# A change to a kernel

A Trainium2 kernel in Tile. Each change is traced through the code before it is run; then its result is given, and at the end why.

## The inputs

From the reference program:

~~~python
D_MODEL = 1024
BATCH = 1
SEQ = 1024
DEPTH = 2
GRID_W = 64
CTX_LEN = 256
HEAD_DIM = 64
GLA_HEADS = 4
NA_HEADS = 6
SWA_HEADS = 6
SWA_KV_HEADS = 2
GLA_W = GLA_HEADS * HEAD_DIM
NA_W = NA_HEADS * HEAD_DIM
SWA_W = SWA_HEADS * HEAD_DIM
SWA_KV_W = SWA_KV_HEADS * HEAD_DIM
MIX_WIDTH = GLA_W + NA_W + SWA_W
GLA_RANK = 16
GLA_TAU = 16.0
GLA_CHUNK = 64
NA_KH = 8
NA_KW = 16
NA_QW = 16
NA_CB = NA_KW + NA_QW
SWA_WINDOW = 128
SWA_BLOCK = 128
ROPE_THETA = 10000.0
NORM_EPS = 1e-6
D_FF = -(-8 * D_MODEL // (3 * 256)) * 256
IN_SPLITS = (GLA_W, GLA_W, GLA_W, GLA_W, GLA_RANK, GLA_RANK, NA_W, NA_W, NA_W, SWA_W, SWA_KV_W, SWA_KV_W)
IN_WIDTH = sum(IN_SPLITS)
kernel_name = 'hybrid_parallel_head_groups_dit'
_drawn_inputs = setup_inputs
def setup_inputs(seed: int = 0) -> dict:
    key = jax.random.key(seed)
    ks = jax.random.split(key, 24)
    f32 = jnp.float32
    D = D_MODEL
    def nrm(k, shape, s):
        return jax.random.normal(k, shape, f32) * s
    return {
        'x': nrm(ks[0], (BATCH, SEQ, D), 1.0),
        'c': nrm(ks[1], (BATCH, D), 1.0),
        'ctx': nrm(ks[2], (BATCH, CTX_LEN, D), 1.0),
        'c_ctx': nrm(ks[3], (D,), 1.0),
        'w_mod': nrm(ks[4], (DEPTH, D, 6 * D), 0.5 * D ** -0.5),
        'b_mod': nrm(ks[5], (DEPTH, 6 * D), 0.02),
        'norm_mix': 1.0 + nrm(ks[6], (DEPTH, D), 0.05),
        'norm_ffn': 1.0 + nrm(ks[7], (DEPTH, D), 0.05),
        'w_in': nrm(ks[8], (DEPTH, D, IN_WIDTH), D ** -0.5),
        'gla_wa2_f': nrm(ks[9], (DEPTH, GLA_RANK, GLA_W), GLA_RANK ** -0.5),
        'gla_ba_f': nrm(ks[10], (DEPTH, GLA_W), 0.5),
        'gla_wa2_b': nrm(ks[11], (DEPTH, GLA_RANK, GLA_W), GLA_RANK ** -0.5),
        'gla_ba_b': nrm(ks[12], (DEPTH, GLA_W), 0.5),
        'gla_norm': 1.0 + nrm(ks[13], (DEPTH, GLA_W), 0.05),
        'na_rpb': nrm(ks[14], (DEPTH, NA_HEADS, 2 * NA_KH - 1, 2 * NA_KW - 1), 0.1),
        'swa_sink': nrm(ks[15], (DEPTH, SWA_HEADS), 0.5),
        'w_out': nrm(ks[16], (DEPTH, MIX_WIDTH, D), MIX_WIDTH ** -0.5),
        'w_gate': nrm(ks[17], (DEPTH, D, D_FF), D ** -0.5),
        'w_up': nrm(ks[18], (DEPTH, D, D_FF), D ** -0.5),
        'w_down': nrm(ks[19], (DEPTH, D_FF, D), D_FF ** -0.5),
        'final_norm': 1.0 + nrm(ks[20], (D,), 0.05),
    }
def setup_inputs(seed=0):
    import zlib
    import numpy as np
    out = dict(_drawn_inputs(seed))
    spreads = {}
    factors = {'norm_mix': 3.772,
     'gla_wa2_f': 3.36,
     'gla_wa2_b': 3.295,
     'gla_norm': 7.884,
     'na_rpb': 8.0,
     'swa_sink': 8.0,
     'norm_ffn': 6.167}
    for name, (base, spread) in spreads.items():
        noise = np.random.default_rng([zlib.crc32(name.encode()), seed]).standard_normal(out[name].shape)
        drawn = base * np.exp(spread * noise) if base else spread * noise
        out[name] = jnp.asarray(drawn.astype(out[name].dtype))
    for name, factor in factors.items():
        out[name] = (out[name] * factor).astype(out[name].dtype)
    return out
~~~

## The kernel

This version passes the check below. Parts that the changes do not touch are left out, as marked.

~~~python
import math
from contextlib import ExitStack
import numpy as np
import concourse.bass as bass
import concourse.tile as tile
from concourse import mybir
from concourse.masks import make_identity
from concourse._compat import with_exitstack
F32 = mybir.dt.float32
F32R = mybir.dt.float32r
I32 = mybir.dt.int32
AF = mybir.ActivationFunctionType
# ... lines 13 to 17 left out
KD = 8
T = 1024
C = 256
N = T + C
DEPTH = 2
FF = 2816
NF = FF // 128
# ... lines 25 to 29 left out
def host_constants():
# ... lines 31 to 43 left out
    for half in range(2):
        for pi, (n, cs) in enumerate(((0, 0), (1, 8), (3, 32))):
            for r in range(8):
                rr = 8 * half + r
                r0 = min(max(rr - 4, 0), 8) - 4 * half
                for c in range(16):
                    cc = 16 * n + c
                    c0 = min(max(cc - 8, 0), 48) - cs
# ... lines 52 to 76 left out
def hybrid_layers(ctx: ExitStack, tc: tile.TileContext, A, K, out):
    nc = tc.nc
    V, S, G, PE, SY = nc.vector, nc.scalar, nc.gpsimd, nc.tensor, nc.sync
    cst = ctx.enter_context(tc.tile_pool(name="cst", bufs=1))
# ... lines 81 to 83 left out
    sm = ctx.enter_context(tc.tile_pool(name="sm", bufs=8))
    ps = ctx.enter_context(tc.tile_pool(name="ps", bufs=1, space=PSUM))
    dr = ctx.enter_context(tc.tile_pool(name="dr", bufs=1, space=DRAM))
    uid = [0]
    def nm(s):
        uid[0] += 1
        return f"{s}_{uid[0]}"
    def t_h(s, dt=F32R):
        return big.tile([128, N], dt, tag="h", name=nm(s), bufs=16)
    def t_s(s, dt=F32):
        return big.tile([128, N], dt, tag="s5", name=nm(s), bufs=9)
    def t_w2(s, shape=(128, 512), dt=F32):
        return wk.tile(list(shape), dt, tag="w2", name=nm(s), bufs=6)
    def t_ev(s):
        return wk.tile([128, 512], F32, tag="ev", name=nm(s), bufs=3)
    def t_rt(s):
        return wk.tile([128, 112], F32, tag="rt", name=nm(s), bufs=2)
    def t_p(s):
        return wk.tile([128, 640], F32, tag="p5", name=nm(s), bufs=4)
    def p_a(s):
        return ps.tile([128, 512], F32, tag="pa", name=nm(s), bufs=2)
    def p_b(s):
        return ps.tile([128, 512], F32, tag="pb", name=nm(s), bufs=3)
    def p_c(s):
        return ps.tile([128, 512], F32, tag="pc", name=nm(s), bufs=3)
# ... lines 109 to 112 left out
    def small(s, w=1):
        return sm.tile([128, w], F32, tag=f"s{w}", name=nm(s), bufs=7)
# ... lines 115 to 151 left out
    modT = [cst.tile([128, 2, 48], F32, name=f"modT{l}") for l in range(DEPTH)]
    av = [cst.tile([128, 2, 2, 8], F32, name=f"av{l}") for l in range(DEPTH)]
# ... lines 154 to 160 left out
    xmD = [dr.tile([128, T], F32, name=f"xmD{k}") for k in range(KD)]
    aD = [dr.tile([128, T], F32, name=f"aD{f}") for f in range(NF)]
# ... lines 163 to 171 left out
    def t_raw(name, shape, dt=F32):
        return wp.tile(shape, dt, tag="wr", name=nm(name), bufs=2)
    def run(gen):
        for _ in gen:
            pass
# ... lines 177 to 191 left out
    def split(raw, name, shape, engine=V):
# ... lines 193 to 197 left out
    def wcols(w, c0, engine=V):
# ... lines 199 to 201 left out
    def wtok(w, pieces, spare=()):
# ... lines 203 to 222 left out
    def modulation_first(l):
        acc = p_a("mod")
        for k in range(KD):
            ws = []
# ... lines 227 to 320 left out
    def square_sums(x, blks):
        ss = {}
        def add(k, blk):
# ... lines 324 to 335 left out
    def token_rstd(ss, n):
        pb = p_b("ssb")
# ... lines 338 to 342 left out
    def across(rq, n):
# ... lines 344 to 349 left out
        rs = t_w2("rs")
        S.activation(rs[:, :n], pr[:, :n], AF.Copy)
        return rs
    def modulate(l, which, x, rs, k, hh, hl, blk, pool):
        o, n = blk
        v = 1 if o == 1024 else 0
        a = av[l][:, which, v, k:k + 1]
        b = modT[l][:, v, 24 * which + k:24 * which + k + 1]
        hi, lo = hh[k][:, o:o + n], hl[k][:, o:o + n]
        t = t_ev("nt")[:, :n]
        if pool:
            G.tensor_tensor(t, x, rs, ALU.mult)
            S.activation(hi, t, AF.Identity, bias=b, scale=a)
            V.tensor_scalar(t, t, a, b, ALU.mult, ALU.add)
            V.tensor_tensor(lo, t, hi.bitcast(F32), ALU.subtract)
        else:
            V.scalar_tensor_tensor(t, x, a, rs, ALU.mult, ALU.mult)
            S.activation(hi, t, AF.Identity, bias=b)
            V.scalar_tensor_tensor(lo, t, b, hi.bitcast(F32), ALU.add, ALU.subtract)
    def block_rstd(ss, blk):
        rq = token_rstd(ss[blk[0]], blk[1])
        return lambda: across(rq, blk[1])
    def norm_block(l, which, x, rs, hh, hl, blk):
        o, n = blk
        for k in range(KD):
            modulate(l, which, x[k][:, o:o + n], rs[:, :n], k, hh, hl, blk, k % 2 == 1)
            yield
# ... lines 377 to 393 left out
        for d, (w2, b2) in enumerate((("gla_wa2_f", "gla_ba_f"), ("gla_wa2_b", "gla_ba_b"))):
# ... lines 395 to 422 left out
    def gla(l, hh, hl, ctx_out, before, given):
# ... lines 424 to 426 left out
        blks = (BC, B0, B1)
# ... lines 428 to 456 left out
        ws = wtok(w_in, ((512, 256), (1024, 32)))
# ... lines 458 to 500 left out
        def finish():
            fb = blks if ctx_out else blks[1:]
            pb = p_b("gms")
# ... lines 504 to 510 left out
            for p in range(2):
                c0, c1 = 20 * p, 20 * p + (20 if ctx_out else 16)
# ... lines 513 to 531 left out
    def gla_block(l, p, d, blk, visit, qT, kT, oT, vtile, st_in, full):
# ... lines 533 to 573 left out
        order = list(range(nch)) if d == 0 else list(range(nch - 1, -1, -1))
# ... lines 575 to 627 left out
    def store_parts(dst, src, o, n, scale, grid=False):
# ... lines 629 to 642 left out
    def swa_proj(l, hh, hl, ctx_out):
        w_in = A["w_in"][l]
        for g in range(2):
            ws = wtok(w_in, ((2208 + 192 * g, 192), (2592 + 64 * g, 64), (2720 + 64 * g, 64)), (2, 3) if g == 0 else ())
            for o, n in (BC, B0, B1):
                sts = []
                for j in range(n // 128):
                    t = o // 128 + j
                    pt = p_a("swp")
                    c0 = 0
                    if o == 1024 and not ctx_out:
                        c0 = 192
                    proj_tok(ws, hh, hl, t, pt[:, c0:320], c0, 320 - c0)
                    st = t_p("swst")
                    with tc.high_priority(600):
# ... lines 658 to 660 left out
                        if o < 1024:
# ... lines 662 to 670 left out
                            G.tensor_tensor(st[:, 0:256], st[:, 0:256], tm[:, 0:256], ALU.add)
                        else:
                            if c0:
                                G.memset(st[:, 128:192], 0.0)
                            V.tensor_copy(st[:, c0:256], pt[:, c0:256])
                    sts.append(st)
                    yield
                for i in range(1 if o == 1024 and not ctx_out else 0, 2):
                    tt = p_a("tab")
                    for j, st in enumerate(sts):
                        PE.transpose(tt[:, j * 128:(j + 1) * 128], st[:, 128 * i:128 * i + 128], ident)
                    with tc.high_priority(600):
                        store_parts(swD[l][2 * g + i], tt, o, n, qsc if i else -0.125)
    def nv_proj(l, hh, hl):
        w_in = A["w_in"][l]
        ws = wtok(w_in, ((1824, 384),), (3,))
        for t in range(10):
            pt = p_a("nvp")
            proj_tok(ws, hh, hl, t, pt, 0, 384)
            ev = t_ev("nvev")
            S.activation(ev[:, :384], pt[:, :384], AF.Copy)
            dst = vD[l][t * 128:(t + 1) * 128, :] if t < 8 else vcD[l][(t - 8) * 128:(t - 7) * 128, :]
            SY.dma_start(dst, ev[:, :384])
            yield
    def nqk_proj(l, hh, hl, ctx_out):
        w_in = A["w_in"][l]
        for p in range(3):
            for qk in range(2):
                w = wcols(w_in, 1056 + 384 * qk + 128 * p)
                for blk in (BC, B0, B1):
                    o, n = blk
                    if blk is BC and qk == 0 and not ctx_out:
                        continue
                    pt = p_a("nqk")
                    proj_T(w, hh, hl, blk, pt)
                    store_parts(naD[l][2 * p + qk], pt, o, n, 1.0 if qk else -0.125, qk == 0 and blk is not BC)
                    yield
# ... lines 708 to 718 left out
    def qk(dst, q, k, qs, ks):
        PE.matmul(dst, qs(q), ks(k[0]), start=True, stop=False)
        line[:] = [PE.matmul(dst, qs(q), ks(k[1]), start=False, stop=True)]
    def softmax_pair(nl, emit_loc, emit_ctx, bias, nsk, m, sums):
        sc = p_c("sc")
        pr = [t_p("P") if nsk is not None else wp.tile([128, 640], F32, tag="wx", name=nm("P"), bufs=8)
              for _ in range(2)]
# ... lines 726 to 728 left out
        for i in range(2 if nl else 0):
            sl.append(p_c("sl"))
            emit_loc(i, sl[i][:, 0:nl])
        for i in range(2):
            V.tensor_scalar(pr[i][:, nl:nl + 256], sc[:, i * 256:(i + 1) * 256], 1.0,
                            BIG if nsk is None else nsk[:, i:i + 1], ALU.mult, ALU.min, accum_out=m[:, i:i + 1])
            if nl:
                V.tensor_tensor_reduce(out=pr[i][:, 0:nl], in0=sl[i][:, 0:nl], in1=bias(i), scale=1.0,
                                       scalar=m[:, i:i + 1], op0=ALU.add, op1=ALU.min, accum_out=m[:, i:i + 1])
        for i in range(2):
            P = pr[i][:, 0:nl + 256]
            exps[:] = [S.activation(P, P, AF.Exp, bias=m[:, i:i + 1], scale=-1.0, accum_out=sums[:, i:i + 1])]
# ... lines 741 to 747 left out
    def turn_pair(pr, nck, banks):
        res = []
        for g, c in enumerate(range(0, nck, 2)):
            w = min(2, nck - c)
            tp = banks[g]("ptp")
            for cc in range(w):
                for i in range(2):
                    line[:] = [PE.transpose(tp[:, (cc * 2 + i) * 128:(cc * 2 + i + 1) * 128],
                                            pr[i][:, (c + cc) * 128:(c + cc + 1) * 128], ident)]
            pT = t_w2("pT")
# ... lines 758 to 761 left out
            res.append(pT)
        return res
    def pv_pair(pT, nck, vfun, op):
        for c in range(nck):
            for i in range(2):
                o = ((c % 2) * 2 + i) * 128
                line[:] = [PE.matmul(op[64 * i:64 * i + 64], vfun(i, c), pT[c // 2][:, o:o + 128],
                                     start=(c == 0), stop=(c == nck - 1), tile_position=(0, 64 * i))]
    def denominators(mins, sums, nt, nsk=None, grid=False):
        bc = t_w2("bc")
        n = 128 * nt
        rr = small("rr", 8)
        if nsk is not None:
            e = small("e", 8)
            V.tensor_tensor(e[:, :2 * nt].rearrange("p (j h) -> p j h", h=2),
                            mins[:, :2 * nt].rearrange("p (j h) -> p j h", h=2),
                            nsk.unsqueeze(1).to_broadcast([128, nt, 2]), ALU.subtract)
            S.activation(e[:, :2 * nt], e[:, :2 * nt], AF.Exp)
            V.tensor_tensor(sums[:, :2 * nt], sums[:, :2 * nt], e[:, :2 * nt], ALU.add)
        V.reciprocal(rr[:, :2 * nt], sums[:, :2 * nt])
        V.tensor_copy(bc[:, :n].rearrange("p (j c) -> p j c", c=64),
                      rr[:, :2 * nt].unsqueeze(2).to_broadcast([128, 2 * nt, 64]))
        rt = p_b("rrt")
        for j in range(nt):
            PE.transpose(rt[:, 128 * j:128 * j + 128], bc[:, 128 * j:128 * j + 128], ident)
        ys = t_w2("ys")
        dst, den = ys[:, :n], rt[:, :n]
        if grid:
            dst = dst.rearrange("p (r n c) -> p r n c", n=4, c=16)
            den = den.rearrange("p (n r c) -> p r n c", r=8, c=16)
        S.activation(dst, den, AF.Copy)
        return ys
    def normalised(ys, op, nt, grid=False):
        n = 128 * nt
        dst, num = ys[:, :n], op[:, :n]
        if grid:
            dst = dst.rearrange("p (r n c) -> p r n c", n=4, c=16)
            num = num.rearrange("p (n r c) -> p r n c", r=8, c=16)
        V.tensor_tensor(dst, dst, num, ALU.mult)
    def pipeline(tiles):
        late = []
        def step(scores=None):
            if scores is None or len(late) == 2:
                turns, values = late.pop(0)
# ... lines 806 to 811 left out
        for scores, turns, values in tiles:
            step(scores)
            late.append((turns, values))
            yield
        while late:
            step()
    def swa_mix(l, ctx_out):
        nn = N if ctx_out else T
        vsw = t_s("vsw")
        SY.dma_start(vsw.rearrange("p (t e) -> p t e", e=128), vswD[l].rearrange("(t p) e -> p t e", p=128))
        ks = [make_k(swD[l][2 * g + 1], 64, t_s) for g in range(2)]
        def tile(pair, qs, nsk, b, i, jt, nt, box):
            lo, hi = (max(i - 1, 0), min(i + 2, 8)) if i < 8 else (0, 0)
            m0 = 128 * (lo - i + 1) if i < 8 else 0
            cks = list(range(lo, hi)) + [8, 9]
            nl = 128 * (hi - lo)
            def qsl(x):
                return x[:, i * 128:(i + 1) * 128]
            def scores():
                if jt == 0:
                    box["m"], box["sums"] = small("m", 8), small("sums", 8)
                box[jt] = softmax_pair(
                    nl,
                    lambda a, dst: qk(dst, qs[a], ks[pair[a][0]], qsl, lambda x: x[:, lo * 128:hi * 128]),
                    lambda a, dst: qk(dst, qs[a], ks[pair[a][0]], qsl, lambda x: x[:, T:N]),
                    lambda a: swam[:, m0:m0 + nl], nsk,
                    box["m"][:, 2 * jt:2 * jt + 2], box["sums"][:, 2 * jt:2 * jt + 2])
            def vf(a, c):
                o = cks[c] * 128 + 64 * pair[a][0]
                return vsw[:, o:o + 64]
            def turns():
                box[jt] = turn_pair(box[jt], len(cks), (p_b, p_b, p_b))
                if jt == nt - 1:
                    box["ys"] = denominators(box["m"], box["sums"], nt, nsk)
            def values():
                if jt == 0:
                    box["op"] = p_b("swo")
                op = box["op"]
                pv_pair(box[jt], len(cks), vf, op[:, 128 * jt:128 * jt + 128])
                if jt == nt - 1:
                    ys = box["ys"]
                    normalised(ys, op, nt)
                    for a in range(2):
                        r0 = 640 + 64 * (3 * pair[a][0] + pair[a][1])
                        G.dma_start(yD[l][b][r0:r0 + 64, :], ys[64 * a:64 * a + 64, :128 * nt])
            return scores, turns, values
        def tiles():
            for pair in (((0, 0), (0, 1)), ((1, 0), (1, 1)), ((0, 2), (1, 2))):
                qs = [make_q(swD[l][2 * g + j // 2], 64 * (j % 2), nn, t_s) for g, j in pair]
                h0, h1 = [3 * g + j for g, j in pair]
                nsk = rev(nsink[l], h0, [[h1 - h0, 2]])
                for b, grp in enumerate(((0, 1, 2, 3), (4, 5, 6, 7), (8, 9))[:3 if ctx_out else 2]):
                    box = {}
                    for jt, i in enumerate(grp):
                        yield tile(pair, qs, nsk, b, i, jt, len(grp), box)
# ... lines 867 to 870 left out
    def na_mix(l, ctx_out):
        nn = N if ctx_out else T
        vctx = t_s("vctx")
        SY.dma_start(vctx[:, 0:768].rearrange("p (t e) -> p t e", e=384), vcD[l].rearrange("(t p) e -> p t e", p=128))
        def tile(p, qs, ks, half, n, nt, gms, vw, box):
            ctx_tile = half == 2
            def qsl(x):
                o = T + 128 * n if ctx_tile else (4 * half + n) * 128
                return x[:, o:o + 128]
            def ksl(x):
                return x[:, 0:T].rearrange("p (r c) -> p r c", c=64)[:, 4 * half:4 * half + 12, CS[n]:CS[n] + 32]
            def scores():
                if n == 0:
                    box["m"], box["sums"] = small("m", 8), small("sums", 8)
                box[n] = softmax_pair(
                    0 if ctx_tile else 384,
                    lambda j, dst: qk(dst, qs[j], ks[j], qsl, ksl),
                    lambda j, dst: qk(dst, qs[j], ks[j], qsl, lambda x: x[:, T:N]),
                    lambda j: gms[j][:, PAT[n] * 384:(PAT[n] + 1) * 384],
                    None, box["m"][:, 2 * n:2 * n + 2], box["sums"][:, 2 * n:2 * n + 2])
            def vf(a, c):
                if c < 3 and not ctx_tile:
                    o = ((n % 2) * 4 + half + c) * 128 + 64 * a
                    return vw[n // 2][:, o:o + 64]
                o = (c if ctx_tile else c - 3) * 384 + 128 * p + 64 * a
                return vctx[:, o:o + 64]
            def turns():
                box[n] = turn_pair(box[n], 2 if ctx_tile else 5, (p_a, p_a, p_b))
                if n == nt - 1:
                    box["ys"] = denominators(box["m"], box["sums"], nt, grid=not ctx_tile)
            def values():
                if n == 0:
                    box["op"] = p_b("nao")
                op = box["op"]
                pv_pair(box[n], 2 if ctx_tile else 5, vf, op[:, n * 128:(n + 1) * 128])
                if n == nt - 1:
                    normalised(box["ys"], op, nt, grid=not ctx_tile)
                    G.dma_start(yD[l][half][256 + 128 * p:384 + 128 * p, :], box["ys"][:, :128 * nt])
            return scores, turns, values
        def tiles():
            for p in range(3):
# ... lines 912 to 919 left out
                if ctx_out:
                    box = {}
                    for n in range(2):
                        yield tile(p, qs, ks, 2, n, 2, None, vw, box)
                gts = []
                for i in range(2):
                    gt = t_raw("gt", [128, 16, 48])
                    h = 2 * p + i
                    t = rpD[l]
                    for r in range(8):
                        src = bass.AP(tensor=t.tensor, offset=t.offset + h * RP_H * RP_W + r * RP_W,
                                      ap=[[1, 16], [RP_W, 16], [1, 48]])
                        SY.dma_start(gt[16 * r:16 * r + 16], src)
                    gts.append(gt)
                for half in range(2):
                    gms = []
                    for i in range(2):
                        gm = t_s("gm")
                        SY.dma_start(gm[:, 0:1152], K["nam"][half])
                        a0 = 4 - 4 * half
                        for pi in range(3):
                            v = gm[:, pi * 384:(pi + 1) * 384].rearrange("p (a b) -> p a b", b=32)
                            G.tensor_tensor(v, v, rev(gts[i], (15 - a0) * 48 + 47 - PCOL[pi], [[-48, 12], [-1, 32]]),
                                            ALU.add)
                        gms.append(gm)
                    box = {}
                    for n in range(4):
                        yield tile(p, qs, ks, half, n, 4, gms, vw, box)
        return pipeline(tiles())
    def out_proj(l, blks):
        yh, yl = [t_h("yh") for _ in range(KD)], [t_h("yl") for _ in range(KD)]
        x = [t_s("x") for _ in range(KD)]
        nn = N if len(blks) == 3 else T
        for k in range(KD):
            SY.dma_start(x[k][:, :nn], xD[l][:, k, :nn])
        ss, add = square_sums(x, blks)
        with tc.issue_after(exps[0].ins):
            S.preload_act_table(AF.Silu)
        def part(grp):
            for o, n in grp:
                for k in range(KD):
                    r = t_w2("yr")
                    SY.dma_start(r[:, :n], yD[l][blkidx[o]][128 * k:128 * k + 128, :])
                    S.activation(yh[k][:, o:o + n], r[:, :n], AF.Copy)
                    V.tensor_tensor(yl[k][:, o:o + n], r[:, :n], yh[k][:, o:o + n].bitcast(F32), ALU.subtract)
            for m in range(KD):
                w = wcols(A["w_out"][l], 128 * m)
                for o, n in grp:
                    pt = either(p_a, p_c, "op")
                    proj_T(w, yh, yl, (o, n), pt)
                    v = 1 if o == 1024 else 0
                    V.scalar_tensor_tensor(x[m][:, o:o + n], pt[:, :n], modT[l][:, v, 16 + m:17 + m],
                                           x[m][:, o:o + n], ALU.mult, ALU.add)
# ... lines 973 to 989 stand in the diff
            wg = wcols(A["w_gate"][l], 128 * f)
            wu = wcols(A["w_up"][l], 128 * f)
            r = t_raw("wd", [128, D])
            SY.dma_start(r, A["w_down"][l, 128 * f:128 * f + 128, :])
            wd = split(r, "wd", [128, D])
            for o, n in blks if f < NF - 1 else last:
                pg = p_a("pg")
                proj_T(wg, hh, hl, (o, n), pg)
                pu = p_a("pu")
                proj_T(wu, hh, hl, (o, n), pu)
                a = t_w2("a")
                S.activation(a[:, :n], pg[:, :n], AF.Silu)
                V.tensor_tensor(a[:, :n], a[:, :n], pu[:, :n], ALU.mult)
                ah, al = t_w2("ah", dt=F32R), t_w2("al", dt=F32R)
                S.activation(ah[:, :n], a[:, :n], AF.Copy)
                V.tensor_tensor(al[:, :n], a[:, :n], ah[:, :n].bitcast(F32), ALU.subtract)
                yield (f, (o, n), None)
                v = 1 if o == 1024 else 0
                for m in range(KD):
                    pd = either(p_b, p_c, "pd")
                    for i, (w, b) in enumerate(((wd[0], ah), (wd[0], al), (wd[1], ah))):
                        PE.matmul(pd[:, :n], w[:, m * 128:(m + 1) * 128], b[:, :n], start=(i == 0), stop=(i == 2))
                    V.scalar_tensor_tensor(x[m][:, o:o + n], pd[:, :n], modT[l][:, v, 40 + m:41 + m],
                                           x[m][:, o:o + n], ALU.mult, ALU.add)
                    if f == NF - 1 and last is blks:
                        add(m, (o, n))
                yield (f, (o, n), ss)
    def t_x(s, dt=F32R):
        return wp.tile([128, 2, 512], dt, tag="wx", name=nm(s), bufs=8)
# ... lines 1019 to 1086 stand in the diff
                G.tensor_tensor(s3, a11, a21, ALU.subtract)
                yield made(s3)
                G.tensor_tensor(s2, s1, a11, ALU.subtract)
                yield made(s2)
                G.tensor_tensor(s3, a12, s2, ALU.subtract)
                yield made(s3)
                yield made(a22)
        feed = weights()
# ... lines 1095 to 1148 stand in the diff
            t = (t_h if f < 16 else t_s)("ha", F32R)
            r = t_w2("ar")
            SY.dma_start(r, aD[f][:, o:o + 512])
            hs.append([t[:, 0:512], t[:, 512:1024]])
            halve(hs[f], r)
        x = []
        for m in range(KD):
            pt = either(p_a, p_b, "pd")
            for f0 in range(0, NF, KD):
                nf = min(KD, NF - f0)
                r = t_raw("wr", [128, KD, 128])
                SY.dma_start(r[:, 0:nf], A["w_down"][l][128 * f0:128 * (f0 + nf), 128 * m:128 * m + 128]
                             .rearrange("(k p) f -> p k f", p=128))
                wh, wl = split(r[:, 0:nf], "wd", [128, nf, 128])
                for f in range(f0, f0 + nf):
                    for q, (w, b) in enumerate(((wh, 0), (wh, 1), (wl, 0))):
                        PE.matmul(pt, w[:, f - f0, :], hs[f][b], start=(f == 0 and q == 0),
                                  stop=(f == NF - 1 and q == 2))
            if m % 2 == 0:
                xm = t_s("xm") if m < 4 else t_p("xm")
                xm2 = xm[:, 512:1024] if m < 4 else t_p("xm")[:, 0:512]
                xm = xm[:, 0:512]
            else:
                xm = xm2
            SY.dma_start(xm, xmD[m][:, o:o + 512])
            V.scalar_tensor_tensor(xm, pt, modT[l][:, 0, 40 + m:41 + m], xm, ALU.mult, ALU.add)
            x.append(xm)
            yield
        for t0 in range(0, 512, 128):
            final_block(x, gain, (t0, 128), o)
            yield
    def final_block(x, gain, blk, base=0):
        for t0 in range(blk[0], blk[0] + blk[1], 128):
            tp = [p_b("ft"), p_c("ft")]
            sq = small("fs", 8)
            fr = sq[:, 2:3]
            for i in range(2):
                for k in range(4):
                    PE.transpose(tp[i][:, k * 128:(k + 1) * 128], x[4 * i + k][:, t0:t0 + 128], ident)
                S.activation(t_ev("fj"), tp[i], AF.Square, accum_out=sq[:, i:i + 1])
            V.tensor_tensor(fr, sq[:, 0:1], sq[:, 1:2], ALU.add)
            inverse_root(fr, fr, 1.0 / D, 1)
            fo = wp.tile([128, D], F32, tag="wx", name=nm("fo"), bufs=8)
            for i in range(2):
                V.scalar_tensor_tensor(fo[:, 512 * i:512 * i + 512], tp[i], fr, gain[:, 512 * i:512 * i + 512],
                                       ALU.mult, ALU.mult)
            SY.dma_start(out[0, base + t0:base + t0 + 128, :], fo)
    def first_load(blk):
# ... lines 1197 to 1200 left out
        for j in range(nt):
            r = t_s("xr")[:, :D]
            t0 = o + j * 128
            src = A["x"][0, t0:t0 + 128, :] if o < T else A["ctx"][0, t0 - T:t0 - T + 128, :]
            SY.dma_start(r, src)
            S.activation(t_w2("junk", (128, D), mybir.dt.bfloat16), r, AF.Square, accum_out=sq[:, j:j + 1])
            raws.append(r)
        inverse_root(sq[:, :nt], sq[:, :nt], 1.0 / D, nt)
        return raws, across(sq, n)
    def first_turn(blk, raws, k, dst):
        n = blk[1]
        tp = p_b("xt")
        for j in range(n // 128):
            PE.transpose(tp[:, j * 128:(j + 1) * 128], raws[j][:, k * 128:(k + 1) * 128], ident)
        S.activation(dst, tp[:, :n], AF.Copy)
        SY.dma_start(xD[0][:, k, blk[0]:blk[0] + n], dst)
        return tp[:, :n]
    ctx_raws, ctx_rs = first_load(BC)
    ctx_x = [t_s("xc") for _ in range(2)]
    def ctx_part(k):
        return ctx_x[k // 4][:, (k % 4) * C:(k % 4 + 1) * C]
    for k in range(KD):
        first_turn(BC, ctx_raws, k, ctx_part(k))
    modulation_first(0)
    for l in range(DEPTH):
        ctx_out = l < DEPTH - 1
        blks = (BC, B0, B1) if ctx_out else (B0, B1)
        if l == 0:
            hh, hl = [t_h("hh") for _ in range(KD)], [t_h("hl") for _ in range(KD)]
            def first_context():
                for k in range(KD):
                    modulate(0, 0, ctx_part(k), ctx_rs[:, :C], k, hh, hl, BC, k % 2 == 1)
            held = {}
            def first_fetch(blk):
                held[blk] = first_load(blk)
            def first_norm(blk):
                raws, rs = held[blk]
                for k in range(KD):
                    xt = first_turn(blk, raws, k, t_p("xe")[:, :blk[1]])
                    modulate(0, 0, xt, rs[:, :blk[1]], k, hh, hl, blk, False)
            given = [wcols(A["w_in"][0], c0, e) for c0, e in ((256, G), (0, G))]
            first_context()
            first_fetch(B0)
            before = {(B0[0], 0): [lambda: first_norm(B0)], (B0[0], 1): [lambda: first_fetch(B1)],
                      (B1[0], 0): [lambda: first_norm(B1)], (B1[0], 1): [load_constants, lambda: prep(0)]}
        else:
            for k in range(KD):
                SY.dma_start(xD[l][:, k, :T], x[k][:, :T])
            given = ()
            before = {(B1[0], 0): pending, (B1[0], 1): [lambda: prep(1)]}
        chain, finish = gla(l, hh, hl, ctx_out, before, given)
        rest = modulation(l, 4, 12, lambda: t_raw("wm", [128, 1024]), p_a) if l == 0 else iter(())
        proj = seq(swa_proj(l, hh, hl, ctx_out), nv_proj(l, hh, hl), nqk_proj(l, hh, hl, ctx_out))
        proj = merge(proj, rest, 2, 1)
# ... lines 1255 to 1263 stand in the diff
                run(down_block(l, o, gain))
            pending = []
            continue
        ahead = iter(())
        if ctx_out:
            ahead = seq(iter((None,) * 12), modulation_aside(l + 1, 0, 12, t_p("mpart"), lambda: halves(t_s("macc")),
                                                             lambda: t_s("sel")[:, 0:512]))
        last = blks if ctx_out else (B0, (512, 256), (768, 256))
        if not ctx_out:
            gain = t_s("gain")[:, 0:D]
            SY.dma_start(gain, A["final_norm"].rearrange("(o d) -> o d", o=1).broadcast_to([128, D]))
        pending = []
        for step in merge(ffn(l, x, hh, hl, blks, last), ahead, 3, 2):
            if step is None:
                continue
            f, blk, ss = step
            if ss is None:
                if f == 0 and blk == blks[-2]:
                    last_norm()
                if f == NF - 1:
                    for job in pending:
                        job()
                continue
            if f == NF - 1 and not ctx_out:
                pending = [lambda blk=blk: final_block(x, gain, blk)]
            if f == NF - 1 and ctx_out:
                rs = block_rstd(ss, blk)
                pending = [lambda m=l + 1, rs=rs, blk=blk: run(norm_block(m, 0, x, rs(), hh, hl, blk))]
    for job in pending:
        job()
_INS = ['x', 'c', 'ctx', 'c_ctx', 'w_mod', 'b_mod', 'norm_mix', 'norm_ffn', 'w_in', 'gla_wa2_f', 'gla_ba_f',
        'gla_wa2_b', 'gla_ba_b', 'gla_norm', 'na_rpb', 'swa_sink', 'w_out', 'w_gate', 'w_up', 'w_down', 'final_norm']
_OUTS = [((1, 1024, 1024), 'float32')]
def kernel(**inputs):
    import numpy as _np
    import concourse.bacc as _bacc
    import concourse.tile as _tile
    from concourse import mybir as _mybir
    from concourse.bass_utils import run_bass_kernel_spmd as _run
    nc = _bacc.Bacc("TRN2", target_bir_lowering=False, num_devices=1)
    arrays, ins, consts = {}, {}, {}
    for name in _INS:
        a = _np.ascontiguousarray(inputs[name])
        arrays[f"in_{name}_dram"] = a
        ins[name] = nc.dram_tensor(f"in_{name}_dram", a.shape, _mybir.dt.from_np(a.dtype), kind="ExternalInput").ap()
    for name, a in host_constants().items():
        arrays[f"in_const_{name}_dram"] = a
        consts[name] = nc.dram_tensor(f"in_const_{name}_dram", a.shape, _mybir.dt.from_np(a.dtype),
                                      kind="ExternalInput").ap()
    outs = []
    for i, (shape, dtype) in enumerate(_OUTS):
        dt = _mybir.dt.from_np(_np.dtype(dtype))
        outs.append(nc.dram_tensor(f"out_{i}_dram", shape, dt, kind="ExternalOutput").ap())
# ... lines 1317 to 1321 left out
~~~

## The check

Each version is built for the chip and then run in the instruction-level simulator with its race detector on. The run must end, and the outputs must be finite and agree with the reference within bounds. A version can fail by a data race, a semaphore race, a deadlock, NaN or inf, wrong values, a read of memory that it has not written, or a refusal by the build. The simulator fills memory that was never written with NaN and refuses most reads of bytes that still belong to an earlier tile. Tile gives a tile its slot at its first write; tiles of one tag take their slots in the order in which the code first writes them, while other ready work may be reordered; a deadlock over slots is found when the kernel is built.

## Change 1, to the kernel above

~~~diff
--- before.py
+++ after.py
@@ -973,17 +973,33 @@
                     add(m, (o, n))
                 yield
         run(part(blks[:-1]))
-        scales = []
         def norms():
             for blk in blks[:-1]:
                 rs = block_rstd(ss, blk)
                 yield
-                scales.append(rs())
-                yield from norm_block(l, 1, x, scales[-1], yh, yl, blk)
+                r = rs()
+                for k in range(KD):
+                    xv, pool = x[k][:, blk[0]:blk[0] + blk[1]], k % 2 == 1
+                    if len(blks) == 2:
+                        SY.dma_start(xmD[k][:, blk[0]:blk[0] + blk[1]], xv)
+                        scaled(l, xv, r, k, yh, yl, blk)
+                    else:
+                        modulate(l, 1, xv, r[:, :blk[1]], k, yh, yl, blk, pool)
+                    yield
         run(merge(part(blks[-1:]), norms(), 1, 2))
-        rs = block_rstd(ss, blks[-1])()
-        scales.append(rs)
-        return x, yh, yl, lambda: run(norm_block(l, 1, x, rs, yh, yl, blks[-1])), scales[-2:]
+        rs = block_rstd(ss, blks[-1])
+        if len(blks) == 2:
+            return x, yh, yl, rs
+        rs = rs()
+        return x, yh, yl, lambda: run(norm_block(l, 1, x, rs, yh, yl, blks[-1]))
+    def scaled(l, xv, rs, k, hh, hl, blk):
+        o, n = blk
+        b = modT[l][:, 0, 24 + k:25 + k]
+        V.scalar_tensor_tensor(xv, xv, av[l][:, 1, 0, k:k + 1], rs[:, :n], ALU.mult, ALU.mult)
+        parts(xv, b, (hh[k][:, o:o + n], hl[k][:, o:o + n]))
+    def parts(v, b, dst):
+        S.activation(dst[0], v, AF.Identity, bias=b)
+        V.scalar_tensor_tensor(dst[1], v, b, dst[0].bitcast(F32), ALU.add, ALU.subtract)
     def ffn(l, x, hh, hl, blks, last):
         ss, add = square_sums(x, blks)
         for f in range(NF):
@@ -1019,68 +1035,82 @@
     def halve(dst, v):
         S.activation(dst[0], v, AF.Copy)
         V.tensor_tensor(dst[1], v, dst[0].bitcast(F32), ALU.subtract)
-    def token_sums(l, x, scales, yh, yl):
-        def part(t, o):
-            return [t[i][:, o:o + 512] for i in range(2)]
-        ops = {w: [None] * 4 for w in ("b11", "b21", "b22", "t1", "t2", "t3", "t4")}
-        a, b = av[l][:, 1, 0], modT[l][:, 0, 24:32]
-        for k in range(KD):
-            SY.dma_start(xmD[k], x[k][:, 0:T])
-        extra = [0]
-        def room(s):
-            extra[0] += 1
-            if extra[0] in (1, 2, 4):
-                t = t_x(s)
-                return [t[:, 0], t[:, 1]]
-            return part2(t_s(s, F32R))
-        def part2(t):
-            return [t[:, 0:512], t[:, 512:1024]]
+    def token_sums(l, x, yh, yl, rs, ops):
+        def half(t, j):
+            return t[:, 512 * j:512 * j + 512]
+        def whole(t):
+            v = t.rearrange("p a b -> p (a b)") if len(t.shape) == 3 else t
+            return [half(v, 0), half(v, 1)]
+        db = sm.tile([128, 4], F32, tag="db", name=nm("db"), bufs=1)
+        V.tensor_tensor(db, modT[l][:, 0, 28:32], modT[l][:, 0, 24:28], ALU.subtract)
+        r = rs()
+        a = av[l][:, 1, 0]
+        def scale(kk):
+            xv = half(x[kk], 1)
+            V.scalar_tensor_tensor(xv, xv, a[:, kk:kk + 1], r, ALU.mult, ALU.mult)
         for k in range(4):
-            u = {}
-            for i, kk in ((1, k), (2, k + 4)):
-                for j in (2, 1):
-                    t = t_w2("u")
-                    V.scalar_tensor_tensor(t, x[kk][:, 512 * (j - 1):512 * j], a[:, kk:kk + 1], scales[j - 1],
-                                           ALU.mult, ALU.mult)
-                    S.activation(t, t, AF.Identity, bias=b[:, kk:kk + 1])
-                    u[i, j] = t
-            ops["b11"][k] = part((yh[k], yl[k]), 0)
-            ops["b21"][k] = part((yh[k + 4], yl[k + 4]), 0)
-            ops["b22"][k] = part((yh[k + 4], yl[k + 4]), 512)
-            ops["t1"][k] = part((yh[k], yl[k]), 512)
-            V.tensor_tensor(u[1, 1], u[1, 2], u[1, 1], ALU.subtract)
-            halve(ops["t1"][k], u[1, 1])
-            G.tensor_tensor(u[1, 2], u[2, 2], u[1, 2], ALU.subtract)
-            ops["t3"][k] = room("t3")
-            halve(ops["t3"][k], u[1, 2])
-            halve(ops["b22"][k], u[2, 2])
-            V.tensor_tensor(u[2, 2], u[2, 2], u[1, 1], ALU.subtract)
-            ops["t2"][k] = room("t2")
-            halve(ops["t2"][k], u[2, 2])
-            G.tensor_tensor(u[2, 1], u[2, 1], u[2, 2], ALU.subtract)
-            ops["t4"][k] = room("t4")
-            halve(ops["t4"][k], u[2, 1])
-        return ops
-    def gates_seven(l, ops):
+            scale(k)
+            v11, v12 = half(x[k], 0), half(x[k], 1)
+            V.tensor_tensor(v11, v12, v11, ALU.subtract)
+            ops["t1"][k] = [half(yh[k], 1), half(yl[k], 1)]
+            halve(ops["t1"][k], v11)
+        yield
+        for k in range(4):
+            scale(k + 4)
+            b2 = modT[l][:, 0, 28 + k:29 + k]
+            t1, v12, v21, v22 = half(x[k], 0), half(x[k], 1), half(x[k + 4], 0), half(x[k + 4], 1)
+            ops["b22"][k] = [half(yh[k + 4], 1), half(yl[k + 4], 1)]
+            ops["t3"][k] = whole(t_s("t3", F32R)) if k != 1 else whole(t_x("t3"))
+            ops["t4"][k] = whole(t_s("t4", F32R)) if k != 0 else whole(t_x("t4"))
+            G.tensor_tensor(t1, v22, t1, ALU.subtract)
+            G.tensor_tensor(v12, v22, v12, ALU.subtract)
+            G.tensor_tensor(v21, v21, t1, ALU.subtract)
+            parts(v12, db[:, k:k + 1], ops["t3"][k])
+            if k == 0:
+                ops["t2"][k] = whole(t_x("t2"))
+            elif k == 1:
+                ops["t2"][k] = whole(t_s("t2", F32R))
+            else:
+                j = 2 * (k - 2)
+                ops["t2"][k] = [[t[j][:, T:N], t[j + 1][:, T:N]] for t in (yh, yl)]
+            if k < 2:
+                parts(t1, b2, ops["t2"][k])
+            else:
+                for i in range(2):
+                    parts(t1[:, 256 * i:256 * i + 256], b2, [d[i] for d in ops["t2"][k]])
+            parts(v22, b2, ops["b22"][k])
+            halve(ops["t4"][k], v21)
+            yield
+    def gates_seven(l, x, yh, yl, rs):
         order = ("b11", "b21", "t1", "t3", "t2", "b22", "t4")
         jobs = [(f, w) for f in range(0, NF, 2) for w in ("w_gate", "w_up")]
+        early = 4
+        ops = {w: [None] * 4 for w in order}
+        for k in range(4):
+            ops["b11"][k] = [yh[k][:, 0:512], yl[k][:, 0:512]]
+            ops["b21"][k] = [yh[k + 4][:, 0:512], yl[k + 4][:, 0:512]]
+        def load(f, name, i):
+            t = t_raw("wr", [128, KD, 128])
+            c0 = 128 * (f + i)
+            SY.dma_start(t, A[name][l][:, c0:c0 + 128].rearrange("(k p) f -> p k f", p=128))
+            tv = t.rearrange("p k f -> p (k f)")
+            return tv[:, 0:512], tv[:, 512:1024]
+        def made(v):
+            t = t_x("ws")
+            dst = [t[:, 0], t[:, 1]]
+            halve(dst, v)
+            return dst
         def weights():
-            for f, name in jobs:
-                r = []
-                for i in range(2):
-                    t = t_raw("wr", [128, KD, 128])
-                    c0 = 128 * (f + i)
-                    SY.dma_start(t, A[name][l][:, c0:c0 + 128].rearrange("(k p) f -> p k f", p=128))
-                    tv = t.rearrange("p k f -> p (k f)")
-                    r.append((tv[:, 0:512], tv[:, 512:1024]))
-                (a11, a12), (a21, a22) = r
-                def made(v):
-                    t = t_x("ws")
-                    dst = [t[:, 0], t[:, 1]]
-                    halve(dst, v)
-                    return dst
+            for f, name in jobs[:early]:
+                a11, a12 = load(f, name, 0)
                 yield made(a11)
                 yield made(a12)
+            for j, (f, name) in enumerate(jobs):
+                a11, a12 = load(f, name, 0)
+                a21, a22 = load(f, name, 1)
+                if j >= early:
+                    yield made(a11)
+                    yield made(a12)
                 s1, s2, s3 = t_w2("s1"), t_w2("s2"), t_w2("s3")
                 G.tensor_tensor(s1, a21, a22, ALU.add)
                 yield made(s1)
@@ -1095,54 +1125,76 @@
         ready = [next(feed) for _ in range(3)]
         def product(i, bank, start):
             w, b = ready.pop(0), ops[order[i]]
-            n = next(feed, None)
-            if n is not None:
-                ready.append(n)
+            new = next(feed, None)
+            if new is not None:
+                ready.append(new)
             for k in range(4):
                 wv = [t.rearrange("p (k f) -> p k f", f=128)[:, k] for t in w]
                 for q, (p, m) in enumerate(((0, 0), (0, 1), (1, 0))):
-                    PE.matmul(bank, wv[p], b[k][m], start=(start and k == 0 and q == 0), stop=(k == 3 and q == 2),
-                              skip_group_check=not start)
-        gates = None
-        for j, (f, name) in enumerate(jobs):
-            up = name == "w_up"
-            pa, pb, pc, pd = p_a("q1"), p_b("q2"), p_c("q5"), (p_b if j % 2 else p_c)("q7")
-            c = [t_p("gs")[:, 0:512] for _ in range(4)] if not up else [None] * 4
-            def result(i):
-                if up:
-                    c[i] = t_ev("us")
-                return c[i]
-            def done(i):
-                if not up:
-                    S.activation(c[i], c[i], AF.Silu)
-                    return
-                G.tensor_tensor(c[i], c[i], gates[i], ALU.mult)
-                SY.dma_start(aD[f + i // 2][:, 512 * (i % 2):512 * (i % 2) + 512], c[i])
-            product(0, pa, True)
+                    pieces = b[k][m] if isinstance(b[k][m], list) else [b[k][m]]
+                    n = 512 // len(pieces)
+                    for c, v in enumerate(pieces):
+                        PE.matmul(bank[:, n * c:n * c + n], wv[p], v, start=(start and k == 0 and q == 0),
+                                  stop=(k == 3 and q == 2), skip_group_check=not start)
+        gates = {}
+        def result(j, i):
+            c = t_ev("us") if j % 2 else t_p("gs")[:, 0:512]
+            gates[j, i] = c
+            return c
+        def done(j, i):
+            c, f = gates[j, i], jobs[j][0]
+            if j % 2 == 0:
+                S.activation(c, c, AF.Silu)
+                return
+            G.tensor_tensor(c, c, gates.pop((j - 1, i)), ALU.mult)
+            SY.dma_start(aD[f + i // 2][:, 512 * (i % 2):512 * (i % 2) + 512], c)
+            gates.pop((j, i))
+        def first_sum(j, pa, pb):
             p1 = t_w2("p1")
             S.activation(p1, pa, AF.Copy)
+            V.tensor_tensor(result(j, 0), p1, pb, ALU.add)
+            done(j, 0)
+        def first_products(j, pa, pb):
+            product(0, pa, True)
             product(1, pb, True)
-            V.tensor_tensor(result(0), p1, pb, ALU.add)
-            done(0)
+            return pa, pb
+        sums = token_sums(l, x, yh, yl, rs, ops)
+        held = {}
+        for j in range(2):
+            held[j] = first_products(j, p_a("q1"), p_b("q2"))
+            first_sum(j, *held[j])
+            if j == 0:
+                next(sums)
+        held[2] = first_products(2, p_c("q1"), p_b("q2"))
+        next(sums)
+        held[3] = first_products(3, p_b("q1"), p_b("q2"))
+        run(sums)
+        for j in range(len(jobs)):
+            if j < early:
+                pa, pb = held.pop(j)
+            else:
+                pa, pb = first_products(j, p_a("q1"), p_b("q2"))
+            if j not in (0, 1):
+                first_sum(j, pa, pb)
+            pc, pd = p_c("q5"), (p_b if j % 2 and j >= early else p_c)("q7")
             product(2, pc, True)
             p5 = t_w2("p5")
             S.activation(p5, pc, AF.Copy)
             product(3, pd, True)
-            c22 = result(3)
+            c22 = result(j, 3)
             S.activation(c22, pd, AF.Copy)
             product(4, pa, False)
             u2 = t_w2("u2")
             S.activation(u2, pa, AF.Copy)
             G.tensor_tensor(p5, p5, u2, ALU.add)
             G.tensor_tensor(c22, c22, p5, ALU.add)
-            done(3)
+            done(j, 3)
             product(5, pc, False)
-            V.tensor_tensor(result(1), u2, pc, ALU.add)
-            done(1)
+            V.tensor_tensor(result(j, 1), u2, pc, ALU.add)
+            done(j, 1)
             product(6, pd, False)
-            V.tensor_tensor(result(2), u2, pd, ALU.add)
-            done(2)
-            gates = c
+            V.tensor_tensor(result(j, 2), u2, pd, ALU.add)
+            done(j, 2)
     def down_block(l, o, gain):
         hs = []
         for f in range(NF):
@@ -1255,9 +1307,9 @@
         run(merge(chain(), proj, 1, 1, False))
         run(merge(seq(finish(), swa_mix(l, ctx_out)), proj, 1, 1))
         run(na_mix(l, ctx_out))
-        x, hh, hl, last_norm, scales = out_proj(l, blks)
+        x, hh, hl, last_norm = out_proj(l, blks)
         if not ctx_out:
-            gates_seven(l, token_sums(l, x, scales, hh, hl))
+            gates_seven(l, x, hh, hl, last_norm)
             gain = t_s("gain")[:, 0:D]
             SY.dma_start(gain, A["final_norm"].rearrange("(o d) -> o d", o=1).broadcast_to([128, D]))
             for o in (0, 512):
~~~

### Trace

1. Hunks in order.
- out_proj tail: for `len(blks) == 2` the B0 columns of `x[k]` go to `xmD[k]`, then `scaled` overwrites them; the B1 `rs` closure is returned unevaluated. `scales` disappears.
- `scaled` and `parts` are new: in-place scaling of x, then a hi/lo split with bias.
- token_sums becomes a generator. Its `SY.dma_start(xmD[k], x[k][:, 0:T])` is removed. It works in place on x and uses tags s5 and wx, a new `db`, and columns T:N of yh and yl.
- gates_seven: four early jobs hold PSUM in pa, pb and pc; `weights` is reordered; `product` accepts split operands.
- Layer loop: the call signature changes.

2. First hunk with real numbers. In the last layer `ctx_out` is False, so `blks = (B0, B1)`, with B0 = (0, 512) and B1 = (512, 512). `for blk in blks[:-1]` runs once, with B0. For k = 0..7, `SY.dma_start(xmD[k][:, blk[0]:blk[0] + blk[1]], xv)` writes xmD columns 0..511, then `scaled` writes xv. The write after the DMA's read is a tracked dependence of Tile on `x[k]`, so the saved data is the unscaled residual. That half closes.

3. Who saves columns 512..1023 of `xmD[k]`? The removed line saved all 1024. The new `scale(kk)` takes `xv = half(x[kk], 1)`, columns 512..1023, and executes `V.scalar_tensor_tensor(xv, xv, a[:, kk:kk + 1], r, ...)` in place, with no DMA before it. `part(blks[-1:])` computes x for B1 and calls `add`; its printed lines contain no DMA into xmD. `rs = block_rstd(ss, blks[-1])` only makes statistics. gates_seven writes only `aD`. No printed line writes those columns of xmD.

4. Who reads them? `run(down_block(l, o, gain))` runs for o in (0, 512). In down_block, `SY.dma_start(xm, xmD[m][:, o:o + 512])` with o = 512 and m = 0..7 reads columns 512..1023. xmD is a bufs=1 DRAM tile per k, and only layer 1 reaches either of its users, so no earlier pass through the loop fills it. Eight reads hit never-written DRAM. The value then enters `V.scalar_tensor_tensor(xm, pt, ..., xm, ALU.mult, ALU.add)`, then final_block, then `out`. The hidden body of `add` in square_sums is unchanged and gives no sign of writing xmD.

5. Could the build stop earlier on slots? PSUM first. Job 0 and job 1 hold both pa banks, because product 4 returns to pa. Their pb banks are finished after `first_sum`. Job 2 takes one pc and one pb, and job 3 takes two pb: pb holds 3 of 3. Main loop j = 0: `pc, pd = p_c("q5"), p_c("q7")`, since j < 4, so pc holds 3 of 3. At j = 1 the two from j = 0 are free. At j = 2 `first_sum` reads its pb; pc is its own q1 plus two. j = 3 has q1 in pb and two in pc. At j = 4, pa and pb are free. No cycle appears. `rs()` runs at `next(sums)` after job 0 and before job 1 writes a bank, so even a pa bank for its hidden `pr` has one free.

6. Tag s5 has 9 slots, of which x holds 8. At k = 0, t3 takes the ninth, while t4 and t2 are t_x. After k = 0, x[0] and x[4] have no further reader, so k = 1 gets two slots for t2 and t4. x[1] and x[5] serve t3 and t4 of k = 2, and x[2] and x[6] serve k = 3. This fits, given that x's last access in each trip precedes the next trip's first writes.

7. Tag wx has 8 slots. Three are long-lived (t2 and t4 of k = 0, t3 of k = 1). `ready` keeps three weights, plus one being used and one being made: 8 at most, and each ws frees after its matmuls. The early feed draws a11 and a12 for four jobs (8), then s1, s3 and s2 of job 0 as draws 9 to 11, which is exactly 3 + 8 products. `order` per job afterwards is t1, t3, t2, b22, t4 with s1, s3, s2, s3 again and a22; the weight order matches: `made(a11), made(a12)` precede for later jobs.

8. Tags p5 and ev. Job 0's four gs tiles fill p5's four slots; (0,0) is consumed by `done(1, 0)`, and the other three at j = 1. Job 2's `first_sum` comes after these. ev carries one us tile at a time up to its DMA. Both fit.

9. Algebra. With v unbiased: t1 = v12 − v11, where the bias cancels. The tile named t1 then becomes v22 − t1, and `parts(t1, b2, ...)` adds b2, giving t2. v12 becomes v22 − v12 with db = b2 − b1, giving t3. v21 − (v22 − t1) equals b21 − t2, giving t4. All agree. `parts(v22, b2, ...)` gives b22. b11 and b21 come from `scaled` on B0.

10. Split t2 for k = 2: pieces yh[0] and yh[1], columns 1024..1279, each 256 wide; for k = 3, yh[2] and yh[3]. They are written by `parts` before product 4, and `start` is False there, so accumulation onto bank pa continues within one region. PE operands are F32R in SBUF, and the Pool operations touch only SBUF, so the PSUM rule for GpSimd in the Trainium skill's PSUM page is respected.

11. Weighing. Steps 5 to 10 give no earlier stop at build or in the early products. Step 4 holds on every schedule: the second down_block reads xmD columns that nothing writes. The simulator fills such memory with NaN, so NaN in rows 512..1023 of the output would be the consequence, but the read itself comes first. The forecast is a read of never-written memory, with NaN as the next most likely label.

Verdict before the run: it reads memory that it has not written, or goes out of bounds (chance of passing: 3 in 100).

### Result

The version produced NaN or inf.

~~~text
NonfiniteError: xmD0_125 has 65536 nan elements, 100%
~~~

## Trying a fix

Steps 3 and 4 found this fault. The message's 65536 elements are 128 partitions by 512 columns, all NaN: `xm` read from `xmD[0]` with `o` = 512. The repair must save `x[kk]`, columns 512 to 1023, for all eight `kk`, before `scale` overwrites them.

~~~diff
--- before.py
+++ after.py
@@ -1048,4 +1048,5 @@
         def scale(kk):
             xv = half(x[kk], 1)
+            SY.dma_start(xmD[kk][:, 512:1024], xv)
             V.scalar_tensor_tensor(xv, xv, a[:, kk:kk + 1], r, ALU.mult, ALU.mult)
         for k in range(4):
~~~

`scale` runs once for each of the eight values of `kk`, so together with the B0 saves every column of `xmD` is written before `down_block` reads it. Tile makes the in-place scaling wait for the DMA's read, so the unscaled residual is kept. No tile, slot or PSUM bank is added. The remaining risk is a wrong value in the reordered products that the NaN hid; the algebra of steps 9 and 10 holds, so a pass is likely. Chance of passing: 90 in 100.

The patched version passed the check.

The run confirms that the missing save of columns 512 to 1023 was the fault: the check passes, though the patched version was not run on a chip. It is a cure, since the real residual reaches `xmD` before `scale` overwrites `x`. Each scaling waits for its save, an order the data needs, and no part of the change is given up. The save could also stand in `part`, after `add(m, (o, n))`, for the last block and only where `len(blks) == 2`: layer 0 runs `part` on the context block too, whose columns lie past the end of `xmD`.

## Why change 1 failed

An operand overwritten in place must be saved first over every column that is read back later. The rule that unwritten memory holds NaN is the checker's. Before the change, `SY.dma_start(xmD[k], x[k][:, 0:T])` saved all 1024 columns, and `x` itself was never scaled in place.

On a chip (not run), tokens 512..1023 would add whatever those bytes held, since the code never stores the residual there.

The trace in hindsight. The forecast was right about the fault: steps 3 and 4 decide it.

Step 11 put the wrong label first, a read of never-written memory. The result is NaN or inf, which it ranked second, and the message names `xmD0` and not `out`.

Step 7 overcounts with "plus one being used and one being made". `product` pops first, which leaves two in `ready`, and the new weight makes three again. Three ready, one in use and three long-lived give 7 of 8.

Step 5's "a pa bank for its hidden `pr`" is a guess about left-out lines.

The first result settles that the build finishes, but it does not test the algebra. The patched version's pass does: the outputs agree with the reference within bounds, as step 9 concluded.

To carry over. When a save to DRAM moves from a whole-tensor copy into a loop over blocks, list the column ranges it now writes against those read later, especially when the source is then overwritten in place and the loop leaves out the last block.
